# A change to a kernel

A Trainium2 kernel in raw Bass. Each change is traced through the code before it is run; then its result is given, and at the end why.

## The inputs

From the reference program:

~~~python
D_MODEL = 1024
BATCH = 1
SEQ = 512
DEPTH = 1
GDN_HEADS = 4
GDN_HEAD_DIM = 128
GDN_WIDTH = GDN_HEADS * GDN_HEAD_DIM
CONV_WIDTH = 4
CHUNK = 64
SWA_HEADS = 8
SWA_HEAD_DIM = 64
SWA_WIDTH = SWA_HEADS * SWA_HEAD_DIM
DILATED_PATTERNS = ((128, 1), (512, 4), (2048, 16))
NUM_BUCKETS = 32
MAX_DISTANCE = 2048
MIX_WIDTH = GDN_WIDTH + SWA_WIDTH
IN_SIZES = (GDN_WIDTH, GDN_WIDTH, GDN_WIDTH, GDN_WIDTH, GDN_HEADS, GDN_HEADS,
            SWA_WIDTH, SWA_WIDTH, SWA_WIDTH)
IN_COLS = sum(IN_SIZES)
D_FF = ((-(-8 * D_MODEL // 3)) + 255) // 256 * 256
RMS_EPS = 1e-6
DEPTH_2 = 2
GRID_W = 64
CTX_LEN = 256
HEAD_DIM = 64
Q_BLOCK = 128
ROPE_THETA = 10000.0
EPS = 1e-6
MIX_HALF = D_MODEL // 2
NA_HEADS = MIX_HALF // HEAD_DIM
NA_WIN_R = 8
NA_WIN_C = 16
DA_VDIM = 2 * HEAD_DIM
DA_HEADS = MIX_HALF // DA_VDIM
GQA_Q_HEADS = MIX_HALF // HEAD_DIM
GQA_KV_HEADS = GQA_Q_HEADS // 4
HY_WIDTH = MIX_HALF
HY_EMB_DIM = 33
HY_FILTER_ORDER = 64
HY_FAST_DECAY = 0.3
def setup_inputs(seed=0):
    out = dict(first_inputs(seed))
    for name, value in second_inputs(seed + 1).items():
        if name != "x":
            out[name + "_2"] = value
    return out
def setup_inputs(seed=0):
    import zlib
    import numpy as np
    out = dict(_drawn_inputs(seed))
    spreads = {}
    factors = {'ffn_conv_b_2': 7.279,
     'na_q_gain_2': 8.0,
     'na_k_gain_2': 8.0,
     'na_rpb_2': 64.0,
     'da_q_gain_2': 8.0,
     'da_k_gain_2': 8.0,
     'da_lambda_q1_2': 6.789,
     'da_lambda_k1_2': 5.757,
     'da_lambda_q2_2': 8.0,
     'da_lambda_k2_2': 8.0,
     'da_subln_gain_2': 4.798,
     'gqa_q_gain_2': 8.0,
     'gqa_k_gain_2': 8.0,
     'hy_conv_b_2': 4.462,
     'hy_b2_2': 2.732,
     'hy_freq_2': 8.0}
    for name, (base, spread) in spreads.items():
        noise = np.random.default_rng([zlib.crc32(name.encode()), seed]).standard_normal(out[name].shape)
        drawn = base * np.exp(spread * noise) if base else spread * noise
        out[name] = jnp.asarray(drawn.astype(out[name].dtype))
    for name, factor in factors.items():
        out[name] = (out[name] * factor).astype(out[name].dtype)
    return out
~~~

## The kernel

This version passes the check below. Parts that the changes do not touch are left out, as marked.

~~~python
import concourse.bass as bass
import numpy as np
from concourse import mybir
from concourse.alu_op_type import AluOpType as ALU
from contextlib import ExitStack
F32 = mybir.dt.float32
R32 = mybir.dt.float32r
ACT = mybir.ActivationFunctionType
AX = mybir.AxisListType
P = 128
D = 1024
DT = D // P
S = 512
CTX = 256
T = S + CTX
F = 2816
FT = F // P
HALF = D // 2
HD = 64
# ... lines 20 to 24 left out
GRID_W = 64
WIN_R, WIN_C = 8, 16
# ... lines 27 to 38 left out
CHUNKS = ((0, 6), (6, 8), (14, 8))
# ... lines 40 to 79 left out
FIRST = {}
UNITS = 0
for _name, _n in STREAM:
    FIRST[_name] = UNITS
# ... lines 84 to 87 left out
class Serial:
    def __init__(self, eng, own):
        self.eng, self.own, self.n, self.at, self.per = eng, own, 0, None, 0
    def enter(self, at, per):
        self.at, self.per, self.begin = at, per, self.n
# ... lines 93 to 95 left out
        self.at = None
def link(e, ins):
    e.n += 1
    ins.then_inc(e.own, 1)
    e.eng.wait_ge(e.own, e.n if e.at is None else e.at * e.per + (e.n - e.per))
class Core:
    def __init__(self, nc, ctx, dram):
        self.nc, self.ctx, self.dram = nc, ctx, dram
        self.at = nc.sbuf_base + (-nc.sbuf_base) % 32
        self.x = self.place("x_res", DT * T).rearrange("p (t n) -> p t n", t=DT)
        h_at = self.at
        self.h_hi = self.place("act_hi", DT * T, R32).rearrange("p (t n) -> p t n", t=DT)
# ... lines 108 to 114 left out
        self.lo1 = self.over(big_at + 4 * 12288, "act_lo_first", DT * S, R32).rearrange("p (t n) -> p t n", t=DT)
# ... lines 116 to 130 left out
        self.at = levels_at + (-levels_at) % 32
        self.ada = self.over(ada_at, "ada_place", 5 * D).rearrange("p (s n) -> p s n", s=5)
# ... lines 133 to 139 left out
        self.ps = ctx.enter_context(nc.psum_tensor("ps", [P, 8 * 512], F32))
        self.sems = {}
        self.slot_landed = [self.sem(f"slot_landed_{i}") for i in range(SLOTS)]
        self.unit_done = self.sem("unit_done")
        self.hi_done = self.sem("hi_done")
        self.lo_done = self.sem("lo_done")
        self.half_used, self.half_hi, self.half_lo = self.sem("half_used"), self.sem("half_hi"), self.sem("half_lo")
        self.ada_rows, self.ada_rows_ready = self.sem("ada_rows"), self.sem("ada_rows_ready")
# ... lines 148 to 155 left out
    def over(self, at, name, cols, dtype=F32):
# ... lines 157 to 161 left out
    def sem(self, name):
        if name not in self.sems:
            self.sems[name] = self.ctx.enter_context(self.nc.semaphore(name))
        return self.sems[name]
    def bank(self, b, n=512, off=0):
        return self.ps[:, b * 512 + off:b * 512 + off + n]
# ... lines 168 to 175 left out
    def par(self, name, i=0, n=1):
        return self.params[:, COL[name][0] + i:COL[name][0] + i + n]
# ... lines 178 to 182 left out
    def slot_ready(self, eng, u, loop=None):
# ... lines 184 to 206 left out
def unit_products(k, pe, buf, u, hi, lo, blocks, widths, ready=None):
    slot = u % SPLITS
    for b in range(blocks):
        if ready is not None:
            pe.wait_ge(ready[0], ready[1] + b + 1)
        if u in HALVED and b in (0, blocks // 2):
            pe.wait_ge(*((k.half_lo, HALVED[u] + 1) if b == 0 else (k.lo_done, u + 1)))
        w = (k.w_hi[:, slot, b * P:(b + 1) * P], k.w_lo[:, slot, b * P:(b + 1) * P])
        col = 0
        for n in widths:
            last = products(pe, k.bank(2 * buf, n, col), w, (hi[:, b, col:col + n], lo[:, b, col:col + n]),
                            b == 0, b == blocks - 1)
            col += n
    last.then_inc(k.unit_done, 1)
def first_units(k, pe, name, hi, lo, widths, ready):
    u0 = FIRST[name]
    pe.wait_ge(k.lo_done, u0 + SPLITS)
    for b in range(DT):
        pe.wait_ge(ready[0], ready[1] + b + 1)
        for i in range(SPLITS):
# ... lines 227 to 235 left out
            if b == DT - 1:
                last.then_inc(k.unit_done, 1)
def dense_tensor(k, pe, name, tiles, hi, lo, widths, evac, ready=None, nbuf=4, behind=None):
    v0 = FIRST[name]
    for j in range(tiles):
# ... lines 241 to 244 left out
        if j >= nbuf:
            pe.wait_ge(evac, j - nbuf + 1)
        if v0 + j not in HALVED:
            pe.wait_ge(k.lo_done, v0 + j + 1)
# ... lines 249 to 259 stand in the diff
            w = (k.w_hi[:, slot, i * width:(i + 1) * width], k.w_lo[:, slot, i * width:(i + 1) * width])
# ... lines 261 to 267 stand in the diff
    return NORMS.index(name)
def keep_warm(k, pe, bank, times):
# ... lines 270 to 276 left out
def norm_square(k, s, name, t, src, n, sq=None):
# ... lines 278 to 285 left out
    s.eng.activation((k.sq if sq is None else sq)[:, buf, 0:n], src[:, t, 0:n], ACT.Square).then_inc(k.sem("norm_squares"), 1)
def norm_gather(k, v, name, t, n, sq=None):
    sq = k.sq if sq is None else sq
    v.eng.wait_ge(k.sem("norm_squares"), DT * norms_before(name) + t + 1)
    v.eng.tensor_tensor(sq[:, 0, 0:n], sq[:, 0, 0:n], sq[:, 1, 0:n], ALU.add).then_inc(k.sem("norm_gathered"), 1)
# ... lines 291 to 297 left out
        last = pe.matmul(k.bank(6, 1, b), sq[:, buf, b * P:(b + 1) * P], k.const("ones_d")[:, 0:1],
                         start=first and b == 0, stop=end, skip_group_check=True)
# ... lines 300 to 303 left out
        last = pe.matmul(k.ps[:, 2048 + b * P:2048 + (b + 1) * P], k.small[:, 104 + b:105 + b].broadcast_to([P, P]),
                         k.const("ident"), start=True, stop=True)
# ... lines 306 to 328 left out
def updated_scalar(k, s, name, before, n):
    for t in range(DT):
        s.eng.wait_ge(k.sem("x_updated"), before + t + 1)
# ... lines 332 to 337 left out
def norm_rstd(k, v, name, part):
    before = sum(2 if other.startswith("mod_") and other != "mod_f1" else 1 for other in NORMS[:norms_before(name)])
    v.eng.wait_ge(k.sem("norm_spread"), before + part + 1)
# ... lines 341 to 370 left out
def swap_halves(s, dst, src):
    for a in range(0, P, HD):
        for to, at in ((a, a + HD // 2), (a + HD // 2, a)):
            s.eng.copy(dst[to:to + HD // 2], src[at:at + HD // 2])
def swapped(k, i):
    return k.mix_flat[:, S * (i % 2):S * (i % 2 + 1)]
# ... lines 377 to 387 stand in the diff
        n, slots = tiles, [[] for _ in range(max(tiles + units, len(jobs)) + 3)]
        for i in range(1, n):
            slots[i].append(i - 1)
        for j in range(n - 1, len(jobs)):
            slots[n + (j - n + 1) // 2].append(j)
        self.slots = slots
    def tensor(self, pe, lo, ready=None):
        k, n = self.k, self.tiles
        for i, events in enumerate(self.slots):
            if i < n:
                u = FIRST[self.name] + i
                size = self.jobs[i][0].shape[-1]
                widths = (S, size - S) if size > S else (S,)
                if i < SPLITS and ready is not None:
# ... lines 402 to 416 stand in the diff
                pe.wait_ge(self.squares, self.b + j + 1)
                if j >= 1:
                    pe.wait_ge(self.rooted, self.b + j)
                last = pe.matmul(k.bank(6), mean, k.sq[:, j % 2, 0:S], start=True, stop=True)
                if size > S:
                    last = pe.matmul(k.bank(7, size - S), mean, k.sq[:, j % 2, S:size], start=True, stop=True)
                last.then_inc(self.summed, 1)
    def scalar(self, s):
        k, n = self.k, self.tiles
        def square(i):
            if i >= len(self.jobs):
# ... lines 428 to 445 stand in the diff
                split_ahead(k, s, FIRST[self.name] + i + 1 + SPLITS)
            elif i < n + self.units:
                split_ahead(k, s, FIRST[self.values] + i - n + 1 + SPLITS)
            if i <= n:
                square(i)
            for j in events:
                _, _, _, eps, factor, _ = self.jobs[j]
                size = self.jobs[j][0].shape[-1]
                s.eng.wait_ge(self.summed, self.b + j + 1)
                if j >= 2:
                    s.eng.wait_ge(self.normed, self.b + j - 1)
                s.eng.activation(k.probs[:, j % 2, 0:size], k.ps[:, 6 * 512:6 * 512 + size], ACT.Sqrt,
# ... lines 458 to 466 stand in the diff
            for j in events:
                x, _, gain, _, _, gain_swap = self.jobs[j]
                size = x.shape[-1]
                if gain_swap is not None:
                    v.eng.wait_ge(self.evac, self.e + j + 1)
                    rope_vector(k, v, x[:, 0:S], swapped(k, j), gain, gain_swap)
                v.eng.wait_ge(self.rooted, self.b + j + 1)
                if j < n:
                    v.eng.wait_ge(self.evac, self.e + j + 1)
                link(v, v.eng.reciprocal(k.rstd[:, 0:size], k.probs[:, j % 2, 0:size]))
                if gain_swap is None:
                    ins = v.eng.scalar_tensor_tensor(x, x, gain, k.rstd[:, 0:size], ALU.mult, ALU.mult)
                else:
                    v.eng.tensor_tensor(x[:, 0:S], x[:, 0:S], k.rstd[:, 0:S], ALU.mult)
# ... lines 481 to 489 stand in the diff
        self.sets = (k.pair_probs[0], k.pair_probs[1], third)
        self.scores, self.maxed, self.exps = k.sem("pair_scores"), k.sem("pair_maxed"), k.sem("pair_exps")
        self.inverted, self.scaled, self.mixed = k.sem("pair_inverted"), k.sem("pair_scaled"), k.sem("pair_mixed")
        self.turned, self.summed, self.stored = k.sem("pair_turned"), k.sem("pair_summed"), k.sem("pair_stored")
        self.parted = k.sem("pair_parted")
        self.copied = {"act": k.sem("pair_copied_act"), "dve": k.sem("pair_copied_dve")}
        self.first = before.last if before is not None else dict(pairs=0, parted=0, scaled=0, mixed=0, chunks=0, act=0, dve=0)
        self.joined = [sum(it["joined"] for it in pairs[:p]) for p in range(len(pairs))]
        self.wide = [sum(it["keys"].shape[-1] > S for it in pairs[:p]) for p in range(len(pairs) + 1)]
        count, N = dict(self.first), len(pairs)
        self.chunks, self.use, self.freed = {}, {}, []
        for p in range(N + 1):
            if p < N:
                it = pairs[p]
                total, self.chunks[p] = it["blocks"] * (1 if it["joined"] else 2), []
                for c, a in enumerate(range(0, total, 4)):
                    by = "dve" if c == 1 and not it["joined"] else "act"
                    count["chunks"], count[by] = count["chunks"] + 1, count[by] + 1
                    self.chunks[p].append((by, len(self.freed), a, min(a + 4, total), count["chunks"], count[by]))
                    self.freed.append((self.copied[by], count[by]))
            if p >= 1:
                self.use[p - 1] = len(self.freed)
                self.freed.append((self.stored, self.nth(p)))
        joined = sum(it["joined"] for it in pairs)
        self.last = dict(pairs=self.nth(N), parted=self.first["parted"] + self.wide[N], mixed=self.first["mixed"] + joined,
                         scaled=self.first["scaled"] + 2 * N - joined, chunks=count["chunks"], act=count["act"], dve=count["dve"])
# ... lines 516 to 524 left out
        at = 2 * T * (p % 2)
        return self.k.pair_turned[:, at + a * P:at + b * P]
    def small(self, p, first, h):
        at = first + 2 * (p % 2) + h
# ... lines 529 to 535 left out
        k, it = self.k, self.pairs[p]
# ... lines 537 to 553 left out
        k, it = self.k, self.pairs[p]
# ... lines 555 to 566 left out
        k, it, use = self.k, self.pairs[p], self.use[p]
# ... lines 568 to 571 left out
        for b, val in enumerate(it["values"]):
# ... lines 573 to 591 left out
    def scalar(self, s):
        k, N = self.k, len(self.pairs)
        def copy(p, first, end):
            for by, use, a, b, turned, _ in self.chunks[p][first:end]:
                if by == "act":
                    s.eng.wait_ge(self.turned, turned)
                    s.eng.copy(self.probs_turned(p, a, b), k.bank(self.turn_bank(use), (b - a) * P)).then_inc(self.copied[by], 1)
        def exp(p, h):
# ... lines 600 to 604 left out
            src, sign = (k.ps[:, at:at + n], 1.0) if it["bias"] is None else (self.probs(p, h), -1.0)
# ... lines 606 to 615 left out
    def vector(self, v, between=None):
        k, N = self.k, len(self.pairs)
        def invert(p, h):
            it = self.pairs[p]
            v.eng.wait_ge(self.exps, 2 * self.nth(p) + h + 1)
            if it["joined"] and h == 1:
                link(v, v.eng.reciprocal(self.small(p, 8, h), self.small(p, 4, h)))
                ins = v.eng.tensor_tensor(self.small(p, 8, h), self.small(p, 8, h), it["factor"], ALU.mult)
            else:
                ins = v.eng.reciprocal(self.small(p, 8, h), self.small(p, 4, h))
            ins.then_inc(self.inverted, 1)
# ... lines 627 to 668 left out
        for p, it in enumerate(self.pairs):
# ... lines 670 to 689 left out
def plain_norm_scalar(k, s, name, weight):
    norm_root(k, s, name, S)
    c0 = DT * LOWERED.index(name)
    for t in range(DT):
        s.eng.wait_ge(k.sem("norm_scaled"), c0 + t + 1)
        s.eng.copy(k.h_hi[:, t, 0:S], k.sq[:, t % 2, 0:S]).then_inc(k.sem("norm_hi"), 1)
    split_half(k, s, weight)
MIXES = ["mix1", "mix_e", "mix_o"]
def mix_split_scalar(k, s, name, n):
    for t in range(DT):
        s.eng.copy(k.h_hi[:, t, 0:n], k.mix[:, t, 0:n]).then_inc(k.sem("mix_hi"), 1)
# ... lines 701 to 706 left out
def post_norm_vector(k, v, name, m, gain):
    norm_invert(k, v, name, S)
    rstd = norm_rstd(k, v, name, 0)
    for t in range(DT):
        link(v, v.eng.scalar_tensor_tensor(m[:, t, 0:S], m[:, t, 0:S], k.par(gain, t), rstd,
                                          ALU.mult, ALU.mult))
        v.eng.tensor_tensor(k.x[:, t, 0:S], k.x[:, t, 0:S], m[:, t, 0:S], ALU.add).then_inc(k.sem("x_updated"), 1)
def residual_vector(k, v, name, layer, n, evac, norm):
    parts = ((0, S), (S, n)) if n > S else ((0, S),)
    for j in range(DT):
        if j >= 2:
            norm_gather(k, v, norm, j - 1, n)
        v.eng.wait_ge(k.unit_done, FIRST[name] + j + 1)
        for q, (a, b) in enumerate(parts):
# ... lines 721 to 723 left out
            if q == len(parts) - 1:
                ins.then_inc(evac, 1)
                v.eng.wait_ge(evac, j + 1)
            else:
                link(v, ins)
class Ffn:
    def __init__(self, k, name, layer, n, ada, norm, total=None):
        self.k, self.name, self.layer, self.n, self.total = k, name, layer, n, total
        self.parts = ((0, S), (S, n)) if n > S else ((0, S),)
        self.u0, self.ada, self.norm = FIRST[name], ada, norm
        self.lin, self.act, self.taps = k.sem("ffn_lin"), k.sem("ffn_act"), k.sem("ffn_taps")
        self.hidden, self.upper, self.ready = k.sem("ffn_hidden"), k.sem("ffn_upper"), k.sem("ffn_ready")
        self.added = k.sem("ffn_added")
        number = ["w_ffn1", "w_ffn2", "w_ffn3"].index(name)
        self.tiles, self.outs = FT * number, DT * len(CHUNKS) * number
        self.convolved = FT * (number - 1)
        if layer is not None:
# ... lines 741 to 753 stand in the diff
        if self.ada is None:
            return
# ... lines 756 to 762 stand in the diff
        if self.ada is None:
            return
        k, at = self.k, ADA * self.ada + n
        w = k.ada[:, 2 + n % 2, :]
        v.eng.wait_ge(k.ada_landed[n % 2], it * 16 + 16 * (at // 2 + 1))
        for q in range(2):
            ins = v.eng.scalar_tensor_tensor(k.ada[:, 4, :], w, 1.0, k.ada[:, q, :], ALU.mult, ALU.mult,
                                             accum_out=k.mod_flat[:, bass.ds(it * 4 + (2 * at + q), 1)])
            if q == 0:
                link(v, ins)
        ins.then_inc(k.ada_used, 1)
        v.eng.wait_ge(k.ada_used, it * 2 + (at + 1))
# ... lines 775 to 780 left out
        for scale in (8, 32):
# ... lines 782 to 785 left out
def ffn_tensor(f, pe, ready):
    k = f.k
    widths = tuple(b - a for a, b in f.parts)
    for c, (m0, nm) in enumerate(CHUNKS):
        off = f.off(c)
        def up(it, static):
            for s in range(4):
                if not static:
                    pe.wait_ge(f.hidden, it * 2 + (f.tiles + m0 + s // 2 - 1))
                elif c and s < 3:
                    pe.wait_ge(f.added, f.outs + DT * c - (1, 0, 2)[s])
                if static and c == 0 and s < SPLITS:
                    if s == 0:
                        first_units(k, pe, f.name, k.h_hi, k.lo3, widths, ready)
                    continue
                if static and f.u0 + off + s in HALVED:
                    unit_products(k, pe, s, f.u0 + off + s, k.h_hi, k.lo3, DT, widths)
                    continue
                pe.wait_ge(k.lo_done, it * 4 + (f.u0 + off + s + 1))
                unit_products(k, pe, s, f.u0 + off + s if static else (f.u0 + off + s) % SPLITS, k.h_hi, k.lo3, DT, widths)
# ... lines 806 to 808 left out
        for j in range(DT):
            if j < 3:
                pe.wait_ge(f.hidden, f.tiles + m0 + nm - 1 + j // 2)
# ... lines 812 to 818 left out
def ffn_scalar(f, s):
    k, n = f.k, f.n
    for c, (m0, nm) in enumerate(CHUNKS):
        u = f.u0 + f.off(c)
        def upper(it, j, half=False):
            s.eng.wait_ge(k.unit_done, it * 4 + (u + j + 1))
            k.slot_ready(s.eng, u + j + 2, (it, 4))
            rest = slice(HALF if half else 0, D)
            s.eng.copy(k.w_hi[:, (u + j) % SPLITS, rest], k.ring[:, (u + j + 2) % SLOTS, rest]).then_inc(k.hi_done, 1)
        def up(it, static):
            for a in range(2):
                m = it * 2 + (m0 + a)
                g = 2048 * a
                tmp = k.probs[:, a, 0:n]
# ... lines 833 to 840 stand in the diff
                    s.eng.activation(tmp, k.ps[:, g:g + n], ACT.Silu).then_inc(f.act, 1)
                else:
                    s.eng.activation(tmp, k.ps[:, g:g + n], ACT.Identity, bias=k.params[:, bass.ds(m + f.b, 1)],
                                     scale=k.params[:, bass.ds(m * 3 + (f.w + 1), 1)]).then_inc(f.lin, 1)
                    s.eng.wait_ge(f.taps, m + (f.convolved + 1))
                    s.eng.activation(tmp, tmp, ACT.Silu).then_inc(f.act, 1)
                if not begun:
# ... lines 848 to 854 stand in the diff
            f.ada_begin(s)
        up(0, True)
        with s.eng.Fori(1, nm // 2) as it:
            up(it, False)
        k.u_next = u + 2 * nm + SPLITS
        for j in range(DT):
            split_ahead(k, s, u + 2 * nm + j + 1 + SPLITS)
# ... lines 862 to 873 stand in the diff
                tmp = k.probs[:, a, :]
                if f.layer is not None:
                    v.eng.wait_ge(f.lin, m + (f.convolved + 1))
                    for q, (lo, hi) in enumerate(f.parts):
                        link(v, v.eng.scalar_tensor_tensor(tmp[:, lo + 1:hi], k.ps[:, g + lo:g + hi - 1],
                                                           k.params[:, bass.ds(m * 3 + f.w, 1)], tmp[:, lo + 1:hi],
                                                           ALU.mult, ALU.add))
                        ins = v.eng.scalar_tensor_tensor(tmp[:, lo:hi - 1], k.ps[:, g + lo + 1:g + hi],
                                                         k.params[:, bass.ds(m * 3 + (f.w + 2), 1)], tmp[:, lo:hi - 1],
                                                         ALU.mult, ALU.add)
                        if q == len(f.parts) - 1:
                            ins.then_inc(f.taps, 1)
                            v.eng.wait_ge(f.taps, m + (f.convolved + 1))
                        else:
                            link(v, ins)
                v.eng.wait_ge(k.unit_done, it * 4 + (u + 2 * a + 2))
                v.eng.wait_ge(f.act, m + (f.tiles + 1))
                v.eng.tensor_tensor(tmp[:, 0:n], tmp[:, 0:n], k.ps[:, val:val + n], ALU.mult).then_inc(f.hidden, 1)
                v.eng.wait_ge(f.upper, m + (f.tiles + 1))
# ... lines 893 to 908 stand in the diff
            if f.norm is not None and c == len(CHUNKS) - 1 and j >= 2:
                norm_gather(k, v, f.norm, j - 1, n, k.probs)
            v.eng.wait_ge(k.unit_done, u + 2 * nm + j + 1)
            if f.layer is None:
# ... lines 913 to 916 left out
            else:
                for q, (a, b) in enumerate(f.parts):
                    ins = v.eng.scalar_tensor_tensor(k.x[:, j, a:b], k.ps[:, buf + a:buf + b],
                                                     k.mod[:, f.layer, 40 + j, q:q + 1], k.x[:, j, a:b],
                                                     ALU.mult, ALU.add)
                    if q < len(f.parts) - 1:
# ... lines 923 to 929 stand in the diff
    b["qkvg"] = k.view(k.big, 0, 16, S)
    b["k_tok"] = k.view(k.big, 8192, 16, P)
# ... lines 932 to 947 left out
def dil_views(k):
    return (k.view(k.big, 0, 4, S), k.view(k.big, 2048, 4, S), k.view(k.big, 4096, 4, HALF),
            k.view(k.big, 6144, 8, S))
def pair(q, keys, values, out, bias=None, factor=None):
    return dict(q=q, keys=keys, values=values, blocks=len(values), out=out, bias=bias, factor=factor,
                joined=factor is not None)
def dil_pairs(k):
    q, key, val, bias = dil_views(k)
# ... lines 956 to 967 left out
def na_pairs(k):
    q, key, val = attn_views(k)
# ... lines 970 to 990 left out
def diff_pairs(k):
    q, key, val = attn_views(k)
# ... lines 993 to 1002 left out
def gqa_pairs(k):
    q, key, val = gqa_views(k)
    return [pair(q[:, t, i * P:(i + 1) * P], key[:, 0, 0:T], [val[:, b, :] for b in range(6)],
                 k.mix[:, t, i * P:(i + 1) * P]) for t in range(4) for i in range(4)]
def pair_stages(k):
    dil = PairAttention(k, dil_pairs(k), k.big[:, 10240:10240 + 2 * S])
    diff = PairAttention(k, diff_pairs(k), k.mix_flat[:, 0:2 * T], dil)
    na = PairAttention(k, na_pairs(k), k.h_flat[:, 0:2 * T], diff)
# ... lines 1011 to 1029 stand in the diff
    first_units(k, pe, "w_gqa", k.h_hi, k.lo2, (S, CTX), (k.sem("norm_lo"), DT * LOWERED.index("mod_a1")))
    def add(t):
        job = GQA + 1 + t
# ... lines 1033 to 1038 left out
    def spread_roots(t):
        pe.wait_ge(k.sem("gqa_inverted"), t + 1)
        if t >= 1:
            pe.wait_ge(normed, GQA + 1 + t)
        for b in range(PAIRS):
            for h in range(2):
                at, r = 32 + 8 * (t % 2) + 2 * b + h, slice(HD * h, HD * h + HD)
                last = pe.matmul(k.ps[r, 7 * 512 + b * P:7 * 512 + (b + 1) * P], k.small[:, at:at + 1].broadcast_to([P, HD]),
                                 k.const("ident"), start=True, stop=True)
        last.then_inc(k.sem("gqa_spread"), 1)
# ... lines 1049 to 1055 stand in the diff
        if t == 0:
            pe.wait_ge(squares, GQA + 1)
            pe.matmul(k.bank(6), k.const("heads64"), k.sq[:, 0, 0:S], start=True, stop=True)
            pe.matmul(k.bank(7, CTX), k.const("heads64"), k.sq[:, 0, S:T], start=True, stop=True).then_inc(summed, 1)
            pe.wait_ge(evac, 2)
# ... lines 1061 to 1071 left out
def gqa_project_scalar(k, s):
    q, key, val = gqa_views(k)
    u0, evac = FIRST["w_gqa"], k.sem("gqa_evac")
    squares, summed, rooted, normed = k.sem("head_squares"), k.sem("head_summed"), k.sem("head_rooted"), k.sem("head_normed")
    s.eng.wait_ge(k.unit_done, u0 + 1)
    split_ahead(k, s, u0 + 1 + SPLITS)
    s.eng.activation(k.sq[:, 0, 0:T], k.ps[:, 0:T], ACT.Square).then_inc(squares, 1)
    swap_halves(s, swapped(k, 0), k.bank(0))
    s.eng.copy(key[:, 0, :], k.ps[:, 0:T]).then_inc(evac, 1)
    split_ahead(k, s, u0 + 2 + SPLITS)
    s.eng.copy(k.probs[:, 1, 0:T], k.ps[:, 1024:1024 + T]).then_inc(evac, 1)
    def root(t):
        s.eng.wait_ge(summed, GQA + 2 + t)
        s.eng.activation(k.small[:, 16 + 8 * (t % 2):24 + 8 * (t % 2)], k.bank(6, 8), ACT.Sqrt, bias=k.par("eps_query"),
                         scale=float(HD)).then_inc(rooted, 1)
    for t in range(4):
        s.eng.wait_ge(k.unit_done, u0 + SPLITS + t + 1)
        split_ahead(k, s, u0 + 2 * SPLITS + t + 1)
        src = k.bank(gqa_bank(t))
# ... lines 1091 to 1106 stand in the diff
            link(s, s.eng.copy(val[:, 4:6, :], k.bank(1, CTX).rearrange("p (b n) -> p b n", b=2)))
    root(3)
def gqa_project_vector(k, v):
    q, key, _ = gqa_views(k)
    evac, rooted, normed = k.sem("gqa_evac"), k.sem("head_rooted"), k.sem("head_normed")
    v.eng.wait_ge(evac, 1)
    rope_vector(k, v, key[:, 0, 0:S], swapped(k, 0), k.par("gqa_k"), k.par("gqa_k_swap"))
    v.eng.wait_ge(rooted, GQA + 1)
    link(v, v.eng.reciprocal(k.rstd[:, 0:T], k.probs[:, 0, 0:T]))
# ... lines 1116 to 1129 stand in the diff
    b["x"] = k.view(k.big, 0, 12, S)
    b["w1"] = k.big[0:EMB, 6144:6144 + ORDER]
# ... lines 1132 to 1177 left out
def start_scalar(k, s):
    s.eng.wait_ge(k.loaded, 32)
# ... lines 1180 to 1189 stand in the diff
    pe.wait_ge(k.sem("dil_tables"), 48)
    hot, rel, logs = k.big[0:BUCKETS, 10240:10240 + LINE], k.big[0:BUCKETS, 10880:10888], k.big[0:1, 10888:10888 + LINE]
    for off, n, b in ((0, 512, 6), (512, LINE - 512, 7)):
        pe.matmul(k.ps[0:8, b * 512:b * 512 + n], rel, hot[:, off:off + n], start=True, stop=False)
        last = pe.matmul(k.ps[0:8, b * 512:b * 512 + n], k.consts[0:1, CCOL["ones"][0]:CCOL["ones"][0] + 8],
# ... lines 1195 to 1207 stand in the diff
    for j in range(8):
        s.eng.wait_ge(k.unit_done, FIRST["w_dil_qk"] + j + 1)
        split_ahead(k, s, FIRST["w_dil_qk"] + j + 1 + SPLITS)
        src = k.bank(2 * (j % 4))
        if j < 4:
            s.eng.activation(q[:, j, :].rearrange("p (b n) -> p b n", b=4)[:, :, ::-1], src.rearrange("p (b n) -> p b n", b=4),
                             ACT.Copy, scale=-HD ** -0.5).then_inc(evac, 1)
        else:
            s.eng.copy(key[:, j - 4, :], src).then_inc(evac, 1)
        s.eng.wait_ge(evac, j + 1)
# ... lines 1218 to 1223 stand in the diff
    for b in range(DT):
        w = slice(b * GATES, (b + 1) * GATES)
        last = products(pe, k.ps[0:GATES, 512:2 * 512], (k.w_hi[:, slot, w], k.w_lo[:, slot, w]),
                        (k.h_hi[:, b, 0:S], k.lo1[:, b, 0:S]), b == 0, b == DT - 1)
    last.then_inc(k.unit_done, 1)
# ... lines 1229 to 1236 left out
    dense_tensor(k, pe, "w_gdn", 16, k.h_hi, k.lo1, (S,), k.sem("gdn_taps"), behind=behind)
def gdn_project_scalar(k, s):
    x = gdn_views(k)["qkvg"]
    split_ahead(k, s, FIRST["w_gdn_gates"] + 1 + SPLITS)
    s.eng.wait_ge(k.unit_done, FIRST["w_gdn_gates"] + 1)
# ... lines 1242 to 1248 left out
    def root(j):
# ... lines 1250 to 1252 left out
        s.eng.activation(k.probs[:, j % 2, 0:S], k.bank(5 + 2 * (j % 2)), ACT.Sqrt, bias=k.par("eps_delta" if j < 4 else "eps"),
                         scale=float(P) if j < 4 else 1.0).then_inc(k.sem("head_rooted"), 1)
    for j in range(16):
        s.eng.wait_ge(k.unit_done, FIRST["w_gdn"] + j + 1)
        split_ahead(k, s, FIRST["w_gdn"] + j + 1 + SPLITS)
        gdn_gates_scalar(k, s, j)
        src = k.bank(2 * (j % 4))
        if j < 12:
            s.eng.activation(x[:, j, :], src, ACT.Copy, scale=k.par("conv_w", 4 * j + 3)).then_inc(k.sem("gdn_lin"), 1)
            s.eng.wait_ge(k.sem("gdn_lin"), j + 1)
        else:
            s.eng.activation(x[:, j, :], src, ACT.Silu).then_inc(k.sem("gdn_gate_left"), 1)
# ... lines 1265 to 1275 left out
        for back in (1, 2, 3):
# ... lines 1277 to 1298 left out
        link(s, s.eng.activation(soft, soft, ACT.Exp, scale=-1.0))
        s.eng.activation(soft, soft, ACT.Ln, bias=k.par("one")[DECAYS]).then_inc(k.sem("gates_exp"), 1)
# ... lines 1301 to 1331 left out
        for row, at, bank in ((y, DECAYS, 1), (beta, slice(0, GH), 3)):
# ... lines 1333 to 1343 left out
        for bank, tile, left in ((0, 8 + h, "masks_v_left"), (1, 4 + h, "masks_k_left")):
# ... lines 1345 to 1369 left out
        link(v, v.eng.tensor_tensor(m["at"][:, blk, :], m["at"][:, blk, :], chunk_mat(k, UPTO, 4), ALU.mult))
# ... lines 1371 to 1389 left out
        for dst, src in ((m["a"][:, blk, :], small_bank(k, base)), (m["at"][:, blk, :], small_bank(k, base + 1)),
                         (m["egc"][:, h, :], k.bank(base + 2))):
# ... lines 1392 to 1593 left out
def hy_project_scalar(k, s):
    x = hy_views(k)["x"]
    for j in range(12):
# ... lines 1597 to 1600 left out
        s.eng.activation(x[:, j, :], k.bank(2 * (j % 4)), ACT.Identity, bias=k.par("hy_conv_b", j),
                         scale=k.par("hy_conv_w", 3 * j + 1)).then_inc(k.sem("hy_lin"), 1)
# ... lines 1603 to 1637 left out
        for half, bank in enumerate((3, 5) if t % 2 == 0 else (7, 1)):
# ... lines 1639 to 1676 left out
def hy_transform_tensor(k, pe, f, cos_src, sin_src, bank):
    tables, col = hy_views(k)["tables"], slice(f * P, (f + 1) * P)
    for n in range(4):
        src = cos_src if n < 2 else sin_src
# ... lines 1681 to 1690 left out
        last = pe.matmul(k.bank(0, 1, c), k.sq[:, 1, c * P:(c + 1) * P], k.const("ones")[:, 0:1], start=True, stop=True)
# ... lines 1692 to 1720 left out
    for f, bank in enumerate((odd_banks, even_banks)):
# ... lines 1722 to 1732 left out
    for f, bank in enumerate((even_banks, odd_banks)):
# ... lines 1734 to 1752 left out
    for f, bank in enumerate((odd_banks, even_banks)):
# ... lines 1754 to 1757 left out
    for f, bank in enumerate((even_banks, odd_banks)):
# ... lines 1759 to 1781 left out
def sync_program(k, sp):
    d = k.dram
    for half, landed in enumerate(k.x_loaded):
        tiles = slice(half * DT // 2, (half + 1) * DT // 2)
# ... lines 1786 to 1791 left out
        def load(a, it=0):
# ... lines 1793 to 1826 left out
def gpsimd_program(k, pool):
    def lower(a, it=0):
# ... lines 1829 to 1839 left out
    def lower_units(first, end):
        for u in sorted(HALVED):
            if first <= u < end:
                lower_run(first, u)
                lower_halves(u)
                first = u + 1
# ... lines 1846 to 1856 left out
    for stage, values, units in (("dil", "w_dil_v", 4), ("diff", "w_diff_v", 4), ("na", "w_na_v", 4),
                                 ("gqa", "w_gqa", 6)):
# ... lines 1859 to 1876 left out
    for name, src, landed in (("w1", "hy_w1", "hy_net_loaded"), ("w2", "hy_w2", "hy_net_loaded"), ("w3", "hy_w3", "hy_net_loaded"),
                              ("feats", "feats", "hy_net_loaded"), ("w4", "hy_w4", "hy_tables"), ("decay", "decay", "hy_tables"),
                              ("tables", "dft", "hy_transforms")):
# ... lines 1880 to 2115 left out
def constants():
# ... lines 2117 to 2134 left out
    first = np.clip(cq - WIN_C // 2, 0, GRID_W - WIN_C)
# ... lines 2136 to 2140 left out
    which = np.arange(P) % (HD // 2)
# ... lines 2142 to 2154 left out
def hyena_tables():
# ... lines 2156 to 2167 left out
    back = np.stack([np.cos(angle), np.sin(angle)]).reshape(4, CTX, 2, P) / S
# ... lines 2169 to 2171 left out
def by_output(w, blocks=DT):
# ... lines 2173 to 2182 left out
def by_chunk(gate, up, down):
    first, out = alternate(gate, up), []
    for m0, nm in CHUNKS:
# ... lines 2186 to 2192 left out
def padded(a, first=0):
# ... lines 2194 to 2197 left out
def layout(i):
# ... lines 2199 to 2213 left out
    for l in range(2):
        up = g["w_up_2"][l]
# ... lines 2216 to 2225 left out
    order = [t + 4 * e for t in range(4) for e in range(2)]
# ... lines 2227 to 2266 left out
def kernel(**inputs):
# ... lines 2268 to 2275 left out
    dram["lines"] = nc.dram_tensor("bias_lines", (8, LINE), F32)
    dram["out"] = nc.dram_tensor("out_0", (P, DT, S), F32, kind="ExternalOutput").ap()
# ... lines 2278 to 2281 left out
~~~

## The check

Each version is built for the chip and then run in the instruction-level simulator with its race detector on. The run must end, and the outputs must be finite and agree with the reference within bounds. A version can fail by a data race, a semaphore race, a deadlock, NaN or inf, wrong values, a read of memory that it has not written, or a refusal by the build. The simulator fills memory that was never written with NaN and refuses most reads of bytes that still belong to an earlier tile.

## Change 1, to the kernel above

~~~diff
--- before.py
+++ after.py
@@ -249,11 +249,18 @@
         unit_products(k, pe, j % nbuf, v0 + j, hi, lo, DT, widths, ready if j == 0 else None)
         if behind is not None:
             behind(j)
-def values_unit(k, pe, name, lo, blocks, width, u):
+def values_unit(k, pe, name, lo, blocks, width, u, units, tiles=None):
     per = D // width
     slot = (FIRST[name] + u) % SPLITS
     pe.wait_ge(k.lo_done, FIRST[name] + u + 1)
-    for b in range(blocks):
+    order = range(blocks)
+    if tiles is not None:
+        evac, evacuated, n = tiles
+        holder = [max(i for i in range(n) if i % 3 == b // 2) for b in range(blocks)]
+        order = sorted(order, key=lambda b: holder[b])
+    for b in order:
+        if tiles is not None and u == 0:
+            pe.wait_ge(evac, evacuated + holder[b] + 1)
         for i in range(per):
             kt = u * per + i
             x = (k.h_hi[:, kt, b * P:(b + 1) * P], lo[:, kt, b * P:(b + 1) * P])
@@ -261,7 +268,23 @@
             pe.matmul(k.bank(b, width), x[0], w[0], start=kt == 0, stop=False, skip_group_check=True)
             pe.matmul(k.bank(b, width), x[0], w[1], start=False, stop=False, skip_group_check=True)
             last = pe.matmul(k.bank(b, width), x[1], w[0], start=False, stop=kt == DT - 1, skip_group_check=True)
-    last.then_inc(k.unit_done, 1)
+        if b == order[-1]:
+            last.then_inc(k.unit_done, 1)
+        elif u == units - 1:
+            last.then_inc(k.sem("values_made"), 1)
+VALUES = {"w_dil_v": (0, 4, None), "w_diff_v": (3, 6, 8), "w_na_v": (8, 6, 8)}
+def values_out(k, e, name, dst, copy, first):
+    before, blocks, n = VALUES[name]
+    order = list(range(blocks))
+    if n is not None:
+        order.sort(key=lambda b: max(i for i in range(n) if i % 3 == b // 2))
+    for at in range(first, blocks, 2):
+        b = order[at]
+        if at < blocks - 1:
+            e.eng.wait_ge(k.sem("values_made"), before + at + 1)
+        else:
+            e.eng.wait_ge(k.unit_done, FIRST[name] + 4)
+        link(e, copy(dst[:, b, :], k.bank(b, HALF)))
 NORMS = ["norm1", "mix1_post", "norm2", "ffn1_post", "mod_a0", "mod_f0", "mod_a1", "mod_f1"]
 LOWERED = ["norm1", "norm2", "mod_a0", "mod_f0", "mod_a1", "mod_f1"]
 def norms_before(name):
@@ -377,11 +400,11 @@
 def rope_vector(k, v, x, xs, gain, gain_swap):
     link(v, v.eng.scalar_tensor_tensor(x, x, gain, k.const("cos", 0, S), ALU.mult, ALU.mult))
     link(v, v.eng.scalar_tensor_tensor(xs, xs, gain_swap, k.const("sin", 0, S), ALU.mult, ALU.mult))
-    link(v, v.eng.tensor_tensor(x, x, xs, ALU.add))
+    v.eng.tensor_tensor(x, x, xs, ALU.add).then_inc(k.sem("head_rotated"), 1)
 class Projection:
-    def __init__(self, k, name, tiles, values, units, width, dst, before, evacuated, turned, jobs):
+    def __init__(self, k, name, tiles, values, units, width, dst, before, evacuated, rotated, turned, jobs):
         self.k, self.name, self.tiles, self.values, self.units = k, name, tiles, values, units
-        self.width, self.dst, self.b, self.e, self.jobs = width, dst, before, evacuated, jobs
+        self.width, self.dst, self.b, self.e, self.r, self.jobs = width, dst, before, evacuated, rotated, jobs
         self.evac, self.backward = k.sem("head_evac"), turned
         self.squares, self.summed = k.sem("head_squares"), k.sem("head_summed")
         self.rooted, self.normed = k.sem("head_rooted"), k.sem("head_normed")
@@ -402,15 +425,13 @@
                     if i == 0:
                         first_units(k, pe, self.name, k.h_hi, lo, widths, ready)
                 else:
-                    if i >= 2:
-                        pe.wait_ge(self.evac, self.e + i - 1)
+                    if i >= 3:
+                        pe.wait_ge(self.evac, self.e + i - 2)
                     if u not in HALVED:
                         pe.wait_ge(k.lo_done, u + 1)
-                    unit_products(k, pe, i % 2, u, k.h_hi, lo, DT, widths)
+                    unit_products(k, pe, i % 3, u, k.h_hi, lo, DT, widths)
             elif i < n + self.units:
-                if i == n:
-                    pe.wait_ge(self.evac, self.e + n)
-                values_unit(k, pe, self.values, lo, T // P, self.width, i - n)
+                values_unit(k, pe, self.values, lo, T // P, self.width, i - n, self.units, (self.evac, self.e, n))
             for j in events:
                 x, mean = self.jobs[j][0:2]
                 size = x.shape[-1]
@@ -428,18 +449,23 @@
                 return
             x = self.jobs[i][0]
             size = x.shape[-1]
-            src = k.ps[:, 1024 * (i % 2):1024 * (i % 2) + size] if i < n else x
+            src = k.ps[:, 1024 * (i % 3):1024 * (i % 3) + size] if i < n else x
             if i >= 2:
                 s.eng.wait_ge(self.summed, self.b + i - 1)
             blocks = (lambda ap: ap.rearrange("p (b n) -> p b n", n=P)) if i < self.backward else (lambda ap: ap)
             back = (lambda ap: blocks(ap)[:, :, ::-1]) if i < self.backward else (lambda ap: ap)
             s.eng.activation(back(k.sq[:, i % 2, 0:size]), blocks(src), ACT.Square).then_inc(self.squares, 1)
-            if i < n:
-                if self.jobs[i][5] is not None:
-                    if i >= 2:
-                        s.eng.wait_ge(self.normed, self.b + i - 1)
-                    swap_halves(s, swapped(k, i), src[:, 0:S])
-                s.eng.copy(back(x), blocks(src)).then_inc(self.evac, 1)
+        def keep(i):
+            x = self.jobs[i][0]
+            size = x.shape[-1]
+            src = k.ps[:, 1024 * (i % 3):1024 * (i % 3) + size]
+            if self.jobs[i][5] is not None:
+                if i >= 2:
+                    s.eng.wait_ge(k.sem("head_rotated"), self.r + i - 1)
+                swap_halves(s, swapped(k, i), src[:, 0:S])
+            if i < self.backward:
+                x, src = x.rearrange("p (b n) -> p b n", n=P)[:, :, ::-1], src.rearrange("p (b n) -> p b n", n=P)
+            s.eng.copy(x, src).then_inc(self.evac, 1)
         for i, events in enumerate(self.slots):
             if i < n:
                 s.eng.wait_ge(k.unit_done, FIRST[self.name] + i + 1)
@@ -458,9 +484,9 @@
                                  bias=k.par(eps), scale=factor).then_inc(self.rooted, 1)
                 if j >= n - 1:
                     square(j + 2)
-        s.eng.wait_ge(k.unit_done, FIRST[self.values] + self.units)
-        for b in range(3, 6):
-            link(s, s.eng.copy(self.dst[:, b, :], k.bank(b, self.width)))
+            if i < n:
+                keep(i)
+        values_out(k, s, self.values, self.dst, s.eng.copy, 1)
     def vector(self, v):
         k, n = self.k, self.tiles
         for events in self.slots:
@@ -481,9 +507,7 @@
                     ins = v.eng.scalar_tensor_tensor(x[:, S:size], x[:, S:size], gain, k.rstd[:, S:size], ALU.mult, ALU.mult)
                 ins.then_inc(self.normed, 1)
                 v.eng.wait_ge(self.normed, self.b + j + 1)
-        v.eng.wait_ge(k.unit_done, FIRST[self.values] + self.units)
-        for b in range(3):
-            link(v, v.eng.tensor_copy(self.dst[:, b, :], k.bank(b, self.width)))
+        values_out(k, v, self.values, self.dst, v.eng.tensor_copy, 0)
 class PairAttention:
     def __init__(self, k, pairs, third, before=None):
         self.k, self.pairs = k, pairs
@@ -741,13 +765,18 @@
             self.w, self.b = COL[f"ffn_w{layer}"][0], COL[f"ffn_b{layer}"][0]
     def off(self, c):
         return 2 * CHUNKS[c][0] + DT * c
-    def step(self, c):
-        return CHUNKS[c][0] + DT * c
+    def step(self, c, a):
+        return CHUNKS[c][0] + DT * c + a + 2 if c else a - 1
+    def steps(self, c, j):
+        if c:
+            return [CHUNKS[c][0] + DT * c + CHUNKS[c][1] + j + 2]
+        n = CHUNKS[0][1] - 1 + j + min((j + 1) // 2, 3)
+        return [n, n + 1] if j in (0, 2, 4) else [n]
     def ada_load(self, s, n, it=0):
         if self.ada is None or n >= ADA:
             return
         k, at = self.k, ADA * self.ada + n
-        if at >= 2:
+        if at >= 2 or n < 2 and not isinstance(it, int):
             s.eng.wait_ge(k.ada_used, it * 2 + (at - 1))
         s.eng.dma_start(k.ada[:, 2 + n % 2, :], k.dram[f"w_ada{self.ada}"][it * 2 + n]).then_inc(k.ada_landed[n % 2], 16)
     def ada_begin(self, s):
@@ -756,7 +785,10 @@
         k = self.k
         s.eng.dma_start(k.ada[:, 0:2, :], bass.AP(k.dram["cond_rows"], 0, [[0, P], [D, 2], [1, D]])).then_inc(k.ada_rows, 16)
         self.ada_load(s, 0)
-        self.ada_load(s, 1)
+    def ada_rows(self, s):
+        if self.ada is None:
+            return
+        k = self.k
         s.eng.wait_ge(k.ada_rows, 16 * (self.ada + 1))
         s.eng.activation(k.ada[:, 0:2, :], k.ada[:, 0:2, :], ACT.Silu).then_inc(k.ada_rows_ready, 1)
     def ada_tile(self, v, n, it=0):
@@ -833,8 +865,6 @@
                 begun = static and c == 0 and a == 0
                 if not begun:
                     upper(it, 2 * a)
-                if static and c == 0 and a == 0:
-                    f.ada_load(s, 2)
                 if not (static and c == 0):
                     s.eng.wait_ge(f.ready, m + (f.tiles - 1))
                 if f.layer is None:
@@ -848,7 +878,10 @@
                     upper(it, 2 * a + 1)
                 s.eng.wait_ge(f.hidden, m + (f.tiles + 1))
                 s.eng.copy(k.hid_hi[:, it * 2 + a, 0:n], tmp).then_inc(f.upper, 1)
-                f.ada_load(s, f.step(c) + a + 3, it)
+                if begun:
+                    f.ada_rows(s)
+                else:
+                    f.ada_load(s, f.step(c, a) + 1, it)
         if c == 0:
             upper(0, 0, True)
             upper(0, 1)
@@ -862,12 +895,13 @@
             if f.norm is not None and c == len(CHUNKS) - 1:
                 s.eng.wait_ge(f.added, f.outs + DT * c + j + 1)
                 norm_square(k, s, f.norm, j, k.x if f.total is None else f.total, n, k.probs)
-            f.ada_load(s, f.step(c) + nm + j + 3)
+            for row in f.steps(c, j):
+                f.ada_load(s, row + 1)
 def ffn_vector(f, v):
     k, n = f.k, f.n
     for c, (m0, nm) in enumerate(CHUNKS):
         u = f.u0 + f.off(c)
-        def up(it):
+        def up(it, static):
             for a in range(2):
                 m = it * 2 + (m0 + a)
                 g, val = 2048 * a, 2048 * a + 1024
@@ -893,16 +927,17 @@
                 v.eng.tensor_tensor(k.hid_lo[:, it * 2 + a, 0:n], tmp[:, 0:n], k.hid_hi[:, it * 2 + a, 0:n].bitcast(F32),
                                     ALU.subtract).then_inc(f.ready, 1)
                 v.eng.wait_ge(f.ready, m + (f.tiles + 1))
-                f.ada_tile(v, f.step(c) + a + 2, it)
+                if static and c == 0:
+                    if a == 1 and f.ada is not None:
+                        v.eng.wait_ge(k.ada_rows_ready, f.ada + 1)
+                        f.ada_tile(v, 0)
+                else:
+                    f.ada_tile(v, f.step(c, a), it)
         per = (2 * (2 * len(f.parts) - 1) if f.layer is not None else 0) + (2 if f.ada is not None else 0)
-        if c == 0 and f.ada is not None:
-            v.eng.wait_ge(k.ada_rows_ready, f.ada + 1)
-            f.ada_tile(v, 0)
-            f.ada_tile(v, 1)
-        up(0)
+        up(0, True)
         with v.eng.Fori(1, nm // 2) as it:
             v.enter(it, per)
-            up(it)
+            up(it, False)
         v.leave(nm // 2 - 1)
         for j in range(DT):
             buf = 1024 * (j % 3)
@@ -923,7 +958,8 @@
                         link(v, ins)
             ins.then_inc(f.added, 1)
             v.eng.wait_ge(f.added, f.outs + DT * c + j + 1)
-            f.ada_tile(v, f.step(c) + nm + j + 2)
+            for row in f.steps(c, j):
+                f.ada_tile(v, row)
     f.ada_end(v)
 def gdn_views(k):
     b = {}
@@ -1011,19 +1047,20 @@
     return dict(dil=dil, diff=diff, na=na, gqa=PairAttention(k, gqa_pairs(k), k.big[:, 4608:4608 + 2 * T], na))
 def na_project(k):
     q, key, val = attn_views(k)
-    return Projection(k, "w_na_qk", 8, "w_na_v", 4, HALF, val, 16, 8, turned=4, jobs=
+    return Projection(k, "w_na_qk", 8, "w_na_v", 4, HALF, val, 16, 8, 8, turned=4, jobs=
                       [(q[:, t, :], k.const("heads64"), k.par("na_q_down"), "eps_query", float(HD), None) for t in range(4)]
                       + [(key[:, t, :], k.const("heads64"), k.par("na_k"), "eps", 1.0, None) for t in range(4)]
                       + [(k.mix[:, 4 + t, :], k.const("heads128"), k.par("subln"), "eps_subln", SUBLN, None)
                          for t in range(4)])
 def diff_project(k):
     q, key, val = attn_views(k)
-    return Projection(k, "w_diff_qk", 8, "w_diff_v", 4, HALF, val, 8, 0, turned=0, jobs=
+    return Projection(k, "w_diff_qk", 8, "w_diff_v", 4, HALF, val, 8, 0, 0, turned=0, jobs=
                       [(q[:, t, :], k.const("heads64"), k.par("da_q"), "eps_query", float(HD), k.par("da_q_swap")) for t in range(4)]
                       + [(key[:, t, :], k.const("heads64"), k.par("da_k"), "eps", 1.0, k.par("da_k_swap")) for t in range(4)])
 GQA = 28
+GQA_ROTATED = 8
 def gqa_bank(t):
-    return 4 if t % 2 == 0 else 0
+    return (4, 0, 2, 4)[t]
 def gqa_project_tensor(k, pe):
     v0, evac = FIRST["w_gqa"], k.sem("gqa_evac")
     squares, summed, rooted, normed = k.sem("head_squares"), k.sem("head_summed"), k.sem("head_rooted"), k.sem("head_normed")
@@ -1049,7 +1086,7 @@
     for t in range(4):
         u = v0 + SPLITS + t
         if t >= 1:
-            pe.wait_ge(evac, (1, 3, 4)[t - 1])
+            pe.wait_ge(evac, (1, 2, 3)[t - 1])
         if u not in HALVED:
             pe.wait_ge(k.lo_done, u + 1)
         unit_products(k, pe, gqa_bank(t) // 2, u, k.h_hi, k.lo2, DT, (S,))
@@ -1091,16 +1128,16 @@
         if t >= 1:
             s.eng.wait_ge(summed, GQA + t)
         s.eng.activation(k.sq[:, (t + 1) % 2, 0:S], src, ACT.Square).then_inc(squares, 1)
-        if t >= 1:
-            s.eng.wait_ge(normed, GQA + t)
-        swap_halves(s, swapped(k, t + 1), src)
-        s.eng.copy(q[:, t, 0:S], src).then_inc(evac, 1)
         if t == 0:
             s.eng.wait_ge(summed, GQA + 1)
             s.eng.activation(k.probs[:, 0, 0:T], k.ps[:, 6 * 512:6 * 512 + T], ACT.Sqrt, bias=k.par("eps"))\
                 .then_inc(rooted, 1)
         else:
             root(t - 1)
+        if t >= 1:
+            s.eng.wait_ge(k.sem("head_rotated"), GQA_ROTATED + t)
+        swap_halves(s, swapped(k, t + 1), src)
+        s.eng.copy(q[:, t, 0:S], src).then_inc(evac, 1)
         if t == 1:
             s.eng.wait_ge(k.sem("gqa_turned"), 1)
             link(s, s.eng.copy(val[:, 0:4, :], k.bank(5).rearrange("p (b n) -> p b n", b=4)))
@@ -1116,14 +1153,24 @@
     v.eng.tensor_tensor(key[:, 0, 0:S], key[:, 0, 0:S], k.rstd[:, 0:S], ALU.mult)
     v.eng.scalar_tensor_tensor(key[:, 0, S:T], key[:, 0, S:T], k.par("gqa_k"), k.rstd[:, S:T], ALU.mult, ALU.mult)\
         .then_inc(normed, 1)
-    for t in range(4):
-        v.eng.wait_ge(evac, 3 + t)
-        rope_vector(k, v, q[:, t, 0:S], swapped(k, t + 1), k.par("gqa_q"), k.par("gqa_q_swap"))
+    def invert(t):
         v.eng.wait_ge(rooted, GQA + 2 + t)
         v.eng.reciprocal(k.small[:, 32 + 8 * (t % 2):40 + 8 * (t % 2)], k.small[:, 16 + 8 * (t % 2):24 + 8 * (t % 2)])\
             .then_inc(k.sem("gqa_inverted"), 1)
+    def rotate(t):
+        v.eng.wait_ge(evac, 3 + t)
+        rope_vector(k, v, q[:, t, 0:S], swapped(k, t + 1), k.par("gqa_q"), k.par("gqa_q_swap"))
+    def scale(t):
         v.eng.wait_ge(k.sem("gqa_spread"), t + 1)
+        v.eng.wait_ge(k.sem("head_rotated"), GQA_ROTATED + 2 + t)
         v.eng.tensor_tensor(q[:, t, 0:S], q[:, t, 0:S], k.bank(7), ALU.mult).then_inc(normed, 1)
+    rotate(0)
+    for t in range(1, 4):
+        invert(t - 1)
+        rotate(t)
+        scale(t - 1)
+    invert(3)
+    scale(3)
     v.eng.wait_ge(normed, GQA + 5)
 def hy_views(k):
     b = {}
@@ -1180,10 +1227,6 @@
     s.eng.wait_ge(k.sem("lam_sums"), 1)
     s.eng.activation(k.small[:, 114:116], k.bank(7, 2), ACT.Exp).then_inc(k.sem("lam_exps"), 1)
     s.eng.wait_ge(k.sem("lam_exps"), 1)
-def values_vector(k, v, name, units, dst, width, blocks):
-    v.eng.wait_ge(k.unit_done, FIRST[name] + units)
-    for b in range(blocks):
-        link(v, v.eng.tensor_copy(dst[:, b, :], k.bank(b, width)))
 def dil_project_tensor(k, pe):
     dense_tensor(k, pe, "w_dil_qk", 8, k.h_hi, k.lo1, (S,), k.sem("dil_project_evac"), (k.sem("norm_lo"), 0))
     pe.wait_ge(k.sem("dil_project_evac"), 8)
@@ -1195,13 +1238,13 @@
                          logs[:, off:off + n], start=False, stop=True)
     last.then_inc(k.sem("dil_lines"), 1)
     for u in range(4):
-        values_unit(k, pe, "w_dil_v", k.lo1, 4, HALF, u)
+        values_unit(k, pe, "w_dil_v", k.lo1, 4, HALF, u, 4)
 def dil_project_vector(k, v):
     v.eng.wait_ge(k.sem("dil_lines"), 1)
     v.eng.tensor_scalar(k.big[0:8, 11528:11528 + LINE], k.ps[0:8, 6 * 512:6 * 512 + LINE], -1.0, None, ALU.mult)\
         .then_inc(k.sem("dil_lines_kept"), 1)
     v.eng.wait_ge(k.sem("dil_lines_kept"), 1)
-    values_vector(k, v, "w_dil_v", 4, dil_views(k)[2], HALF, 4)
+    values_out(k, v, "w_dil_v", dil_views(k)[2], v.eng.tensor_copy, 0)
 def dil_project_scalar(k, s):
     q, key, _, _ = dil_views(k)
     evac = k.sem("dil_project_evac")
@@ -1218,6 +1261,7 @@
     s.eng.wait_ge(k.sem("dil_lines_kept"), 1)
     s.eng.dma_start(k.dram["lines"].ap(), k.big[0:8, 11528:11528 + LINE]).then_inc(k.sem("dil_lines_out"), 16)
     split_ahead(k, s, FIRST["w_dil_v"] + 4 + SPLITS)
+    values_out(k, s, "w_dil_v", dil_views(k)[2], s.eng.copy, 1)
 def gdn_project_tensor(k, pe):
     slot = FIRST["w_gdn_gates"] % SPLITS
     pe.wait_ge(k.lo_done, FIRST["w_gdn_gates"] + 1)
~~~

### Trace

1. The diff, hunk by hunk.
   - `values_unit` gains `units, tiles`, a block order, per-bank waits on `evac`, and a new semaphore `values_made`. `values_out` drains banks 0-5 on two engines.
   - `rope_vector` ends with an increment of `head_rotated` instead of `link`.
   - `Projection` uses three PSUM buffers (banks 0-1, 2-3, 4-5), `keep(i)` runs after the events, and `r` is added.
   - `Ffn` gets a new schedule of `ada` rows: `step`, `steps`, `ada_load`, `ada_rows`, static and loop parts.
   - The gqa stage changes `gqa_bank` to (4, 0, 2, 4), its `evac` waits to (1, 2, 3), and the order of `root`, `invert`, `rotate` and `scale`.
   - The dil stage drains its values with both engines.

2. `Projection`, PE side. Unit i goes to buffer i % 3 and waits `evac >= e + i - 2` from i = 3. For i = 3 that is e+1, the copy of tile 0, which held buffer 0. For i = 7 it is e+6, the copy of tile 5, hence tile 4 too; 7 % 3 = 1 = 4 % 3. The reuse is covered.

3. Does i = 2, which waits for no `evac`, overwrite live data in banks 4-5? In diff, `ps[:, 2048...]` is the norm spread. The printed `first_units` waits `ready` for all eight blocks, and these follow the norm's scaling reads. In na, attention precedes. PE waits `squares >= b + 1` in slot 1, a scalar increment issued after scalar's attention work. Whether a vector read of bank 4 or 5 is still open depends on attention lines left out. This stays a residual risk, not a finding.

4. `values_unit` with n = 8. Holders: banks 0,1 → tile 6; 2,3 → 7; 4,5 → 5. The order is 4, 5, 0, 1, 2, 3 with waits e+6, e+6, e+7, e+7, e+8, e+8. Each matches the last tile in that bank pair. `square(i)` reads the bank before `keep(i)` on the same queue. The Trainium skill ("TensorE: Matmul & The Clock Gate") calls the ScalarE queue strict FIFO, so the `evac` of the later copy covers the square.

5. `values_made`: dil gives 3, diff 5, na 5, so bases 0, 3, 8 agree with `VALUES`. In the last unit each block but `order[-1]` increments it, while `order[-1]` increments `unit_done` once per unit. `values_out` sorts by the same key. Vector takes positions 0, 2, 4 and scalar 1, 3, 5; position 5 waits `unit_done` at FIRST + 4. Every bank is drained once and after its last matmul. PE is then in another bank, so no collision arises.

6. Is there a cycle from delaying `keep`? Scalar in slot i: `unit_done` i, `square(i)` (sum of i-2), root of job i-1 (its sum follows unit i on PE), then `keep(i)`. PE's unit i needs only `keep(i-3)`. Vector's job i-1 needs `keep(i-1)`, and root i-1 needs `normed` of job i-3. In slot 7 PE sums job 6 before slot 8 waits `keep(7)`. No cycle.

7. `swapped(k, i)` is reused every second tile. `keep(i)` waits `head_rotated >= r + i - 1`, the rotation of tile i-2; for i = 7 that is 6, covering tile 5. Only diff (8) and gqa rotate, so `GQA_ROTATED = 8` agrees. In gqa the key is rotation 9 and q0 is 10. Scalar at t = 1 waits 9 and writes parity 0 (the key's); at t = 2 it waits 10 and writes parity 1 (q0's). Both right.

8. `rope_vector` no longer waits for its final add. Does a vector read of `x` follow too soon? In `Projection` and for the gqa key the next vector operation is `link(v, v.eng.reciprocal(...))`, whose completion is waited before `x * rstd`. The Trainium skill ("VectorE: DVE Perf Modes") measures that a semaphore or one intervening DVE operation removes the stale read; here both stand between. For q, `scale(t)` waits `GQA_ROTATED + 2 + t`, precisely rotation t+2. Closed.

9. gqa banks. t = 1 writes bank 0 after `evac` 1 (key out of banks 0-1). t = 2 writes bank 2 after 2 (values out of 2-3). t = 3 writes bank 4 after 3 (q0 out). Value turns sit in banks 5 and 1, which `(S,)`-wide units do not touch.

10. gqa order. Vector: rotate 0; invert 0, rotate 1, scale 0; and so on. `spread_roots(t)` needs inverted t+1 and `normed` GQA+1+t, that is scale t-1; scale t waits that spread. Scalar's `root(t-1)` now precedes `evac` of q_t, but its sum needs an earlier square, not that copy. No cycle. Does `root(2)` overwrite `small[16:24]` before `invert(0)` reads it? The old `normed` wait is gone, and rotated 10 precedes `invert(0)`. The remaining order is `summed`: PE must issue spread 0, which waits `gqa_inverted`, before add 2. PE's calls are in lines left out. The spread's pairing with units makes that likely.

11. FFN rows. Tiles: static a = 1 does row 0; the loop with it = 1, 2 does `2*it + a - 1` = 1..4. `steps(0, j)` gives [5,6], [7], [8,9], [10], [11,12], [13], [14], [15]. Chunk 1 covers 16..31, chunk 2 32..47. The old last row is also 30+8+7+2 = 47, so 48 rows are covered once. Loads: row 0 in `ada_begin`, 1 at static a = 1, then 2..5, 6 to 47 in sequence; 48 is refused by `n >= ADA`.

12. Negative index: loop a = 0, n = -1, `at` = -1. At it = 1 the tile reads buffer 2 + (-1 % 2) = 3 and waits `ada_landed[1] >= 16 + 16*(-1//2 + 1)` = 16, the first odd load. Output columns are 4 - 2 = 2 and 3, and `ada_used` is waited at 2. All fit row 1. With `ada` = 1, `at` = 47 the wait is 400, the 25th odd load.

13. Load waits: row 2 (it = 1, n = 0) waits `ada_used >= 1`, enabled by the new `not isinstance(it, int)` clause; row 3 waits 2. Row 7 in down step 0 waits 6, tile 5, done by vector in that same step; vector needs only PE's unit 0, whose split scalar issued before. No cycle. `ada_rows` follows the first tile and precedes vector's wait on `ada_rows_ready`. The method lives on `Ffn`, the semaphore on `Core`, so no name clash. `per` still counts two `ada` links per iteration; `enter` takes `begin` afresh, so the shorter static part does no harm.

14. dil handover: scalar now reads banks 1 and 3. PE's next score matmuls need that drain ordered. The stage handover lies in lines left out; diff and na already drained with both engines, which suggests it covers both.

15. Weighing. Every count that can be formed agrees. The riskiest new accesses are PE's unguarded write of banks 4-5 at i = 2 in na, dil's scalar drain, and `root(2)` on `small[16:24]`. The norm waits close the first for diff, and `pe.wait_ge(self.squares, self.b + j + 1)` orders na behind scalar. A fault would appear as a data race. The forecast is a pass, with that as the remaining doubt.

Verdict before the run: it passes the check (chance of passing: 75 in 100).

### Result

The version passed the check. It also gave the right result on a Trainium2 chip.

## Why change 1 passed

A near version failed with a data race:

~~~text
RaceCondition: Single-core race (core 0)
WRITE(w_hi_61) without proper synchronization with prior op READ(w_hi_61) which is PE instruction #233, but this WRITE is only synchronized with PE instructions through #212.
Prior Instruction I-1293 :  PE Matmult out=[dt.float32@ps_set+1536:[[4096, 128], [1, 512]]] in=[dt.float32r@w_hi_61_set:[[2048, 128], [1, 512]], dt.float32r@act_lo_first_55_set+384:[[4096, 128], [1, 128]]] start_tensor_calc=False stop_tensor_calc=False tile_size=(128, 128) tile_position=(0, 0) 
[cut]
~~~

From that version to this one:

~~~diff
--- before.py
+++ after.py
@@ -269,8 +269,9 @@
             pe.matmul(k.bank(b, width), x[0], w[1], start=False, stop=False, skip_group_check=True)
             last = pe.matmul(k.bank(b, width), x[1], w[0], start=False, stop=kt == DT - 1, skip_group_check=True)
-        if u == units - 1:
+        if b == order[-1]:
+            last.then_inc(k.unit_done, 1)
+        elif u == units - 1:
             last.then_inc(k.sem("values_made"), 1)
-    pe.sem_inc(k.unit_done, 1)
-VALUES = {"w_dil_v": (0, 4, None), "w_diff_v": (4, 6, 8), "w_na_v": (10, 6, 8)}
+VALUES = {"w_dil_v": (0, 4, None), "w_diff_v": (3, 6, 8), "w_na_v": (8, 6, 8)}
 def values_out(k, e, name, dst, copy, first):
     before, blocks, n = VALUES[name]
@@ -280,5 +281,8 @@
     for at in range(first, blocks, 2):
         b = order[at]
-        e.eng.wait_ge(k.sem("values_made"), before + at + 1)
+        if at < blocks - 1:
+            e.eng.wait_ge(k.sem("values_made"), before + at + 1)
+        else:
+            e.eng.wait_ge(k.unit_done, FIRST[name] + 4)
         link(e, copy(dst[:, b, :], k.bank(b, HALF)))
 NORMS = ["norm1", "mix1_post", "norm2", "ffn1_post", "mod_a0", "mod_f0", "mod_a1", "mod_f1"]
@@ -892,6 +896,6 @@
                 s.eng.wait_ge(f.added, f.outs + DT * c + j + 1)
                 norm_square(k, s, f.norm, j, k.x if f.total is None else f.total, n, k.probs)
-            for n in f.steps(c, j):
-                f.ada_load(s, n + 1)
+            for row in f.steps(c, j):
+                f.ada_load(s, row + 1)
 def ffn_vector(f, v):
     k, n = f.k, f.n
@@ -955,6 +959,6 @@
             ins.then_inc(f.added, 1)
             v.eng.wait_ge(f.added, f.outs + DT * c + j + 1)
-            for n in f.steps(c, j):
-                f.ada_tile(v, n)
+            for row in f.steps(c, j):
+                f.ada_tile(v, row)
     f.ada_end(v)
 def gdn_views(k):
~~~

The change moves `last.then_inc(k.unit_done, 1)` in `values_unit` under `if b == order[-1]:`, so each unit's completion still rides on its last matmul. Later writes of the `w_hi` slot rely on `unit_done`. The near version used a standalone `pe.sem_inc(k.unit_done, 1)`. The PSUM page of the Trainium skill gives the rule: an increment on a sequencer instruction can fire while the matmul is in flight; one attached to the matmul fires on completion.

The message fits. Its matmul writes bank 3 (1536 / 512), reads `act_lo_first` at 384 and has stop False, so it is dil, block 3, `kt == 0`. In a 24-matmul unit it is the 21st, and 212 + 21 = 233: consistent with the checker crediting the writer with nothing from this unit. The writer is likely the split refilling that slot; the message does not name it.

In this version one matmul carries one increment: the last block signals `unit_done`, the others in the last unit signal `values_made`. That gives 3 + 5 + 5 increments and bases 0, 3, 8, and `values_out` waits `unit_done` for the last position. The kernel before the change attached its increment to `last` too. The loop variable renamed from `n` to `row` in the FFN parts is a separate repair: the near version overwrote the `n` of `k, n = f.k, f.n`. The message does not concern it.

The trace in hindsight. Step 5 decided it: it found that `order[-1]` increments `unit_done` once per unit and recounted bases 0, 3, 8. It tied this only to draining the banks, never to reuse of the `w_hi` slot, and did not say that the increment rides on the matmul. One figure in step 2 is false: for i = 7, `self.e + i - 2` is e+5, the copy of tile 4 itself, not e+6 and tile 5. Its conclusion stands, because tile 4 is the one that held buffer 1. Steps 11 to 13 recount correctly, including wait 16 at row 1 and wait 400 at `at` = 47. Step 3 (attention before na), step 10 (`add` and `spread_roots` calls) and step 14 (stage handover) rested on left-out lines. The passing run shows that the simulator reported no race there; the correct chip result agrees but does not prove each order.

To carry over. When a change moves a completion signal off or between matmuls, check that each increment is attached to the last matmul whose operands or output the waiter will overwrite or read, or to a later matmul or a drain, and recount the bases when one signal is split over two semaphores.
